# A change to a kernel

A Trainium2 kernel in raw Bass. Each change is traced through the code before it is run; then its result is given, and at the end why.

## The inputs

From the reference program:

~~~python
D_MODEL = 1024
BATCH = 1
SEQ = 512
DEPTH = 2
HEAD_DIM = 64
N_Q_HEADS = 8
N_KV_HEADS = 2
ATTN_WIDTH = N_Q_HEADS * HEAD_DIM
KV_WIDTH = N_KV_HEADS * HEAD_DIM
LRU_HEADS = 4
LRU_WIDTH = LRU_HEADS * HEAD_DIM
CONV_GROUPS = 4
CONV_WIDTH = CONV_GROUPS * HEAD_DIM
MIX_WIDTH = ATTN_WIDTH + LRU_WIDTH + CONV_WIDTH
IN_SPLITS = (ATTN_WIDTH, KV_WIDTH, KV_WIDTH, LRU_WIDTH, LRU_WIDTH, CONV_WIDTH, CONV_WIDTH, CONV_WIDTH)
IN_PROJ_WIDTH = sum(IN_SPLITS)
WINDOW = 128
BLOCK = 128
LRU_CONV_K = 4
SHORT_CONV_K = 3
LRU_C = 8.0
D_FF = ((8 * D_MODEL // 3 + 127) // 128) * 128
N_SUBLAYERS = 3
N_MOD = 3 * N_SUBLAYERS
EPS = 1e-6
NEG_INF = -1e30
GRID_W = 64
CTX_LEN = 256
N_MIXERS = 4
QBLOCK = 128
ROPE_BASE = 10000.0
LN_EPS = 1e-5
RMS_EPS = 1e-6
NEG_INF_2 = -1e30
DEEPNORM_ALPHA = (2.0 * DEPTH) ** 0.25
DEEPNORM_BETA = (8.0 * DEPTH) ** -0.25
MLA_HEADS = 16
MLA_NOPE_DIM = 64
MLA_ROPE_DIM = 32
MLA_V_DIM = 64
MLA_Q_LORA = 384
MLA_KV_LORA = 256
NA_HEADS = 16
NA_ROWS = 8
def setup_inputs(seed=0):
    out = dict(first_inputs(seed))
    for name, value in second_inputs(seed + 1).items():
        if name != "x":
            out[name + "_2"] = value
    return out
def setup_inputs(seed=0):
    import zlib
    import numpy as np
    out = dict(_drawn_inputs(seed))
    spreads = {}
    factors = {'attn_sinks': 2.971,
     'lru_gate_a_b': 8.0,
     'lru_gate_x_b': 8.0,
     'g_final': 2.831,
     'ctx_2': 5.454,
     'ada_b_2': 8.0,
     'ffn_conv_b_2': 37.583,
     'mla_q_norm_2': 8.0,
     'mla_kv_norm_2': 8.0,
     'mla_w_qb_2': 4.497,
     'na_rpb_2': 64.0}
    for name, (base, spread) in spreads.items():
        noise = np.random.default_rng([zlib.crc32(name.encode()), seed]).standard_normal(out[name].shape)
        drawn = base * np.exp(spread * noise) if base else spread * noise
        out[name] = jnp.asarray(drawn.astype(out[name].dtype))
    for name, factor in factors.items():
        out[name] = (out[name] * factor).astype(out[name].dtype)
    return out
~~~

## The kernel

This version passes the check below. Parts that the changes do not touch are left out, as marked.

~~~python
import numpy as np
import concourse.bass as bass
from concourse import mybir
F32 = mybir.dt.float32
F32R = mybir.dt.float32r
ACT = mybir.ActivationFunctionType
ALU = mybir.AluOpType
AX_X = mybir.AxisListType.X
ds = bass.ds
P = 128
D = 1024
S = 512
C = 256
KD = D // P
# ... lines 15 to 17 left out
HALVES = ((0, 12), (12, FC - 12))
# ... lines 19 to 25 left out
NQ, HD = 8, 64
# ... lines 27 to 30 left out
T = C + S
# ... lines 32 to 35 left out
GRID, NA_ROWS, NA_COLS, QC, KC_ = 64, 8, 16, 16, 32
ROWS = S // GRID
WIDE = QC + KC_
BAND = [min(max(j * QC - NA_COLS // 2, 0), GRID - KC_) for j in range(GRID // QC)]
# ... lines 40 to 47 left out
class Chain:
    def __init__(self, eng, sem):
        self.eng, self.sem, self.n = eng, sem, 0
# ... lines 51 to 58 left out
    def loop(self, count, per, body, unroll=0):
        for i in range(unroll):
            body(i, i == count - 1)
        if unroll == count:
            return
        start = self.n - unroll * per
        if count > unroll + 1:
            with self.eng.Fori(unroll, count - 1) as i:
                self.n = start + i * per
                body(i, False)
        self.n = start + (count - 1) * per
        body(count - 1, True)
        assert self.n == start + count * per, (self.n - start - (count - 1) * per, per)
# ... lines 72 to 99 left out
def gu_step(w, half, norm_first, gemv, conv=None, N=S, ctx=False):
    k0, n = HALVES[half]
    wp = weight_panels(w)
    return dict(kind="gu", iters=n // 2, shapes=[(KD, 2 * P)] * 2, n=n, wait_h=norm_first, gemv=gemv, conv=conv, k0=k0, N=N, ctx=ctx,
# ... lines 104 to 113 left out
def dn_step(w, half, gate, gemv, N=S, ctx=False, sums=None):
    k0, nk = HALVES[half]
    wp = weight_panels(w)
    return dict(kind="dn", iters=KD // 2, shapes=[(nk, P)] * 2, nk=nk, gate=gate, gemv=gemv, N=N, ctx=ctx, sums=sums,
                dma=lambda i, j: [(None, wp[:, k0:k0 + nk, ds(j * P + i * (2 * P), P)])],
                totals=dict(down0=KD // 2, down1=KD // 2, **(squares_before_tail(1) if sums == "square" else SUMS[sums])))
def proj_step(dma, gate, gemvs=(), ctx_gate=None, sums=None, order=tuple(range(KD))):
    return dict(kind="proj", iters=2, shapes=[(KD, 2 * P)] * 2, gate=gate, gemvs=list(gemvs), ctx_gate=ctx_gate, sums=sums, order=order, N=S, ctx=False,
                dma=dma, totals=dict(proj0=2, proj1=2, **(squares_before_tail(2) if sums == "square" else SUMS[sums])))
# ... lines 123 to 168 left out
    return dict(kind="mla_in", iters=1, shapes=[(KD, hi - lo) for lo, hi in spans] + [(KD, P)],
                dma=dma,
                totals=dict(low_out=4, low_sq=5, low_sum=2, low_dev=2, low_full=5, low_hi=5, low_lo=5,
                            pe_rot=1, pe_key=1, rope_in=48))
# ... lines 173 to 183 left out
    return dict(kind="mla", iters=n, shapes=[(3, PER * DQ), (2, PER * P)], dma=dma,
                totals=dict(fill_made=11 * n, fill_out=11 * n, q_rot=n,
                            s_made=pairs * n, s_max=units * n, s_exp=units * n, s_shared=units * n,
                            turned0=units * n, turned1=units * n, copied0=units * n, copied1=units * n,
                            s_weighted=pairs * n, s_kept=PER * n))
# ... lines 189 to 194 left out
        kind, n = NA_PANELS[j]
# ... lines 196 to 199 left out
    return dict(kind="na", iters=1, shapes=[(KD, 2 * P)] * len(NA_PANELS), dma=dma,
                totals=dict(fill_made=na_made(32), fill_out=33, bias_in0=PER // 2 * n * 16 * ROWS, bias_in1=PER // 2 * n * 16 * ROWS,
                            bias_made=2 * NA_ALL, na_mask=16, band_in=n * 16 * 4 * ROWS, s_biased=NA_ALL,
                            s_made=NA_ALL, s_max=NA_ALL, s_exp=NA_ALL, turned0=NA_ALL, turned1=NA_ALL,
                            copied0=NA_ALL, copied1=NA_ALL, s_weighted=NA_ALL, s_shared=NA_ALL, s_kept=KD, h_hi=KD, h_ready=KD))
# ... lines 205 to 219 left out
    kind, n = part[0], part[1]
# ... lines 221 to 228 left out
        tot.update(deviation=1)
    if mode == "ln_x":
        tot.update(centred=KD)
# ... lines 232 to 236 left out
        tot.update(x_new=KD)
    if mode in ("rms_h", "mod_h") or then:
        tot.update(h_full=KD, h_hi=KD, h_ready=KD)
    return dict(kind="norm", mode=mode, A=A, B=B, N=N, ctx=ctx, dst=dst, then=then, fused=fused, totals=tot)
# ... lines 241 to 244 left out
        tot.update(half_used=1, half_added=1, squared=2 * n, square_summed=2)
    if g is not None:
        tot.update(x_new=KD)
    return dict(kind="rms", then=then, tail=tail, mods=mods, g=g, totals=tot)
# ... lines 249 to 252 left out
        tot.update(ctx_used=1)
    return dict(kind="ln", tail=tail, A=A, B=B, then=then, totals=tot)
def mods_step(need, lo, hi, plus=(), half=()):
    return dict(kind="mods", need=need, spans=[(lo, hi, lo)] if isinstance(lo, int) else lo, plus=plus, half=half, totals={})
# ... lines 257 to 265 left out
        before = steps[-1] if l else None
# ... lines 267 to 300 left out
    return dict(kind="mixer", iters=1, shapes=[(KD, 2 * P)] * 8, dma=dma, l=l, gemvs=list(gemvs), w=a["w_in"][l],
                totals=dict(in_evac=8, lconv=2, gates_mm=2, gates_r=2, gates_i=2, lru_t=1, lru_m=1, lru_q=1, lru_h=1,
                            gelu=1, y_lru=1, y_sc=1, lam_in=1, lam_exp=1, at_s_read=8, at_s=8, at_max=8, at_exp=8, at_p=8, at_t0=8, at_t1=8, at_pt0=8, at_pt1=8,
                            at_o=8, y_at=4, h_hi=8, h_ready=8, misc_in=160))
# ... lines 305 to 313 left out
def build(nc, a, out, upto=99, probe=False):
# ... lines 315 to 322 left out
    PLAN = plan_block1(a, col)
    PLAN = (PLAN + plan_block2(a, col, PLAN[-1]))[:upto]
    PLAN.append(dict(kind="store", probe=probe, totals=dict(o_tr=4, o_out=4)))
    n_panels, n_gemvs, raw_count = 0, 0, [0, 0]
    for st in PLAN:
        st["shapes"] = st.get("shapes", [])
        st["iters"] = st.get("iters", 0)
        st["p0"] = n_panels
        st["raw0"] = tuple(raw_count)
        st["n_dma"] = [len(st["dma"](0, j)) for j in range(len(st["shapes"]))]
        for j, n in enumerate(st["n_dma"]):
            raw_count[j % 2] += 16 * n * st["iters"]
        n_panels += len(st["shapes"]) * st["iters"]
# ... lines 336 to 339 left out
        n_gemvs += len(st.get("gemvs", ())) + (st["iters"] if st.get("gemv") is not None else 0)
    streams = [st for st in PLAN if st["shapes"]]
    for st, following in zip(streams, streams[1:] + [None]):
        st["following"] = following
    for before, st in zip(PLAN, PLAN[1:]):
        st["pre"] = before if before["kind"] in ("rms", "ln") else None
    totals = Counts()
    for st in PLAN:
# ... lines 348 to 365 left out
    raw = sb("raw", [P, 2, 2048])
    w_hi = sb("w_hi", [P, 2, 2048], F32R)
    w_lo = sb("w_lo", [P, 2, 2048], F32R)
# ... lines 369 to 372 left out
    hid_hi = sb("hid_hi", [P, 12 * S], F32R)
# ... lines 374 to 376 left out
    prod_t = sb("prod_t", [P, 2, S])
# ... lines 378 to 449 left out
    nk = sb("nk", [P, 2, T], at=g_raw_at + 4096)
# ... lines 451 to 463 left out
    ps_g, ps_u, ps_d = ps_all[:, 0:2, :], ps_all[:, 2:4, :], ps_all[:, 4:6, :]
    scaled = ps_all[:, 2:4, 0:HT]
    stats = ps_all[:, 7, :], ps_all[:, 5, :]
    dev_col, r_col, gs_col, ga_col = rstd[:, 0:4], rstd[:, 4:8], rstd[:, 8:8 + KD], rstd[:, 8 + KD:8 + 2 * KD]
    bs_col, gb_col = rstd[:, 40:40 + KD], rstd[:, 48:48 + KD]
    ln_stats = ps_all[:, 5, :], ps_all[:, 7, :]
# ... lines 470 to 476 stand in the diff
    def half(k, h):
        return slice(k * S + h * HT, k * S + (h + 1) * HT)
    def tail_name(t):
        return {"dn": "down", "proj": "proj"}[t["kind"]]
    def tail_bank(t, k, h):
        bank = (5, 4)[h] if t["kind"] == "dn" else (2, 4)[h] + k - (KD - 2)
# ... lines 483 to 487 left out
    def w_view(t, slot, shape):
        nk, n = shape
        return t[:, slot, 0:nk * n].rearrange("p (k n) -> p k n", n=n)
    def ahead(st, i, j, last):
        per = len(st["shapes"])
        if j + 2 < per:
            return st, i, j + 2
        if not last:
            return st, i + 1, j + 2 - per
        f = st["following"]
# ... lines 498 to 503 stand in the diff
        return st["raw0"][j % 2] + i * per + upto
    block_cm = nc.Block()
    block = block_cm.__enter__()
    @block.sync
    def _(sp):
        def load_panel(st, i, j):
            parts = st["dma"](i, j)
            if not (st["p0"] == 0 and isinstance(i, int) and i == 0 and j < 2):
                sp.wait_ge(sem["w_split_lo"], number(st, i, j) - 1)
            for where, ap in parts:
                dst = w_view(raw, j % 2, st["shapes"][j])
# ... lines 515 to 518 left out
                sp.dma_start(dst, ap).then_inc(sem[f"raw_in{j % 2}"], 16)
        def gemv_ap(g, i=0):
# ... lines 521 to 526 left out
            return weight_panels(w[l])[:, :, ds(off + i * GP, GP)]
# ... lines 528 to 535 left out
        def load_biases():
            sp.wait_ge(sem["table_zero"], 1)
            for t in range(2):
                sp.dma_start(table[:, t, 16:47], a["na_rpb_2"][0].rearrange("h m n -> (h m) n")[t * 120:(t + 1) * 120, :]).then_inc(sem["table_in"], 16)
        def spread_biases():
            sp.wait_ge(sem["table_in"], 32)
            for t in range(2):
                for q in range(QC):
                    sp.dma_start(wide[q, t * 120 * WIDE:(t + 1) * 120 * WIDE].rearrange("(m n) -> m n", n=WIDE), table[:, t, 15 - q:15 - q + WIDE]).then_inc(sem["wide_in"], 16)
        early = None
        for st in PLAN:
# ... lines 547 to 556 left out
            elif st["kind"] == "mixer":
# ... lines 558 to 563 left out
                for m, name in enumerate(("lru_gate_a_w", "lru_gate_x_w")):
                    for h in range(4):
                        q = HD * (h % 2)
                        sp.wait_ge(sem["consts"], 5)
# ... lines 568 to 584 left out
            elif st["kind"] == "na":
# ... lines 586 to 593 left out
                def bands(i):
                    sp.wait_ge(sem["fill_out"], b["fill_out"] + (8 * i + 4 if i else 3))
                    for j in range(4):
                        for row in range(ROWS):
                            p0, q0 = (row % 4) * KC_, (row % 2) * GRID + BAND[j]
                            sp.dma_start(nvb[i % 2][p0:p0 + KC_, j, row // 4, :], nv[i % 2][q0:q0 + KC_, 2 + row // 2, :]).then_inc(sem["band_in"], 16)
# ... lines 600 to 602 left out
                sp.wait_ge(sem["wide_in"], 16 * 2 * QC)
# ... lines 604 to 619 left out
            elif st["shapes"] and st["kind"] in ("gu", "dn", "proj", "mla"):
                def one(i, g, loaded=False):
                    for j in range(0 if loaded else len(st["shapes"])):
# ... lines 623 to 633 left out
                if st["kind"] == "proj":
                    one(0, None, st is early)
                    one(1, None)
                    continue
                start = 0
                if st["p0"] == 0:
                    one(0, st.get("gemv"), True)
                    start = 1
                with sp.Fori(start, st["iters"]) as i:
                    one(i, st.get("gemv"))
                if st["p0"] == 0:
# ... lines 645 to 649 left out
        b = PLAN[-1]["base"]
        for t in range(4):
            sp.wait_ge(sem["o_out"], b["o_out"] + t + 1)
            sp.dma_start(out[0].rearrange("(t p) n -> p t n", p=P)[:, t, :], x_out[:, t, :]).then_inc(sem["stored"], 16)
        sp.wait_ge(sem["stored"], 64)
        sp.wait_ge(sem["wide_in"], 16 * 2 * QC)
    @block.gpsimd
    def _(pool):
        pool.memset(mean_m[:, :], 1.0 / D).then_inc(sem["consts"], 1)
        pool.memset(ones[:, :], 1.0).then_inc(sem["consts"], 1)
        pool.memset(eps[:, 0:1], EPS_RMS).then_inc(sem["consts"], 1)
        pool.memset(eps[:, 1:2], EPS_LN).then_inc(sem["consts"], 1)
        pool.memset(gate_w[:, :, :, :], 0.0).then_inc(sem["consts"], 1)
        pool.memset(table[:, :, :], 0.0).then_inc(sem["table_zero"], 1)
        def split_lo(target):
# ... lines 665 to 670 stand in the diff
        def h_low(b, n, k, N, full, to):
            hi, lo = to
            pool.wait_ge(sem["h_hi"], b["h_hi"] + n + 1)
            nc.gpsimd.tensor_tensor(lo[:, k * N:(k + 1) * N], full, hi[:, k * N:(k + 1) * N].bitcast(F32),
                                    ALU.subtract).then_inc(sem["h_ready"], 1)
        split_lo((streams[0], 0, 0))
        split_lo((streams[0], 0, 1))
        for st in PLAN:
# ... lines 679 to 684 left out
            elif st["kind"] == "mixer":
                for j in range(6):
                    split_lo(ahead(st, 0, j, True))
                order = [(4, lt[:, 0, :]), (5, lt[:, 1, :]), (6, sxt[:, 0, :]), (7, sxt[:, 1, :])] + [(i, mq[:, i, :]) for i in range(4)]
                for j in (6, 7):
                    split_lo(ahead(st, 0, j, True))
# ... lines 691 to 698 left out
            elif st["kind"] == "mla_in":
                for j in range(4):
                    split_lo(ahead(st, 0, j, True))
                for k in range(5):
                    pool.wait_ge(sem["low_hi"], b["low_hi"] + k + 1)
                    nc.gpsimd.tensor_tensor(low_lo[:, k, :], low[:, k, :], low_hi[:, k, :].bitcast(F32), ALU.subtract).then_inc(sem["low_lo"], 1)
            elif st["kind"] == "na":
# ... lines 706 to 720 left out
                for j in range(2):
                    split_lo(ahead(st, 0, j, True))
                for u in range(NA_ALL):
                    if u + 2 < NA_ALL:
                        made(u + 2)
                    for part in na_fill(u) or ():
                        if na_ends(part):
                            split_lo(ahead(st, 0, na_panel(part), True))
# ... lines 729 to 731 left out
            elif st["kind"] in ("gu", "dn", "proj", "mla"):
                inner = st.get("inner")
                context = st["kind"] == "dn" and inner and inner["ctx"]
                def one(i, last):
                    for j in range(len(st["shapes"])):
                        split_lo(ahead(st, i, j, last))
# ... lines 738 to 740 left out
                Chain(pool, sem["pool_chain"]).loop(st["iters"], 0, one, unroll=st["iters"] if context else 0)
    def rms_act(st, b, act, split_hi_part):
# ... lines 743 to 754 left out
        def high(n):
            h, k = n // KD, n % KD
            act.wait_ge(sem["h_full"], b["h_full"] + n + 1)
            c0 = st["then"][1] + k
            nc.scalar.activation(h_hi[:, half(k, h)], scaled[:, n % 2, :], ACT.Identity, bias=modc[:, c0:c0 + 1]).then_inc(sem["h_hi"], 1)
        act.wait_ge(sem["consts"], 5)
# ... lines 761 to 766 left out
        follow = tail and ahead(tail, tail["iters"] - 1, 1, True)
        for n in range(2 * KD):
            high(n)
# ... lines 770 to 773 left out
            if tail and n in (3, 6):
                split_hi_part(follow, n // 6)
    def ln_act(st, b, act, split_hi):
# ... lines 777 to 785 left out
        def high(n):
            h, k = n // KD, n % KD
            act.wait_ge(sem["h_full"], b["h_full"] + n + 1)
            nc.scalar.activation(h_hi[:, half(k, h)], scaled[:, n % 2, :], ACT.Identity, bias=bs_col[:, k:k + 1]).then_inc(sem["h_hi"], 1)
# ... lines 790 to 794 left out
        split_hi(ahead(tail, 1, 1, True))
        deviation(0)
        for n in range(2 * KD):
            high(n)
# ... lines 799 to 805 left out
    def mixer_act(st, b, act, split_hi):
        l = st["l"]
        dest = [lx[:, :, :], lg[:, :, :], sct[:, :, :], sxt[:, :, :], sbt[:, :, :], None, mq[:, 0:2, :], mq[:, 2:4, :]]
        def evac(j):
            act.wait_ge(sem["panel_used"], st["p0"] + j + 1)
# ... lines 811 to 816 left out
            split_hi(ahead(st, 0, j, True))
# ... lines 818 to 840 left out
        ins.then_inc(sem["act_chain"], 1)
# ... lines 842 to 846 left out
        def high(n, k, full):
            nc.scalar.activation(h_hi[:, k * S:(k + 1) * S], full, ACT.Copy).then_inc(sem["h_hi"], 1)
# ... lines 849 to 881 left out
    def mla_in_act(st, b, act, split_hi):
# ... lines 883 to 897 left out
        for j in range(3):
            act.wait_ge(sem["panel_used"], st["p0"] + j + 1)
# ... lines 900 to 905 left out
        act.wait_ge(sem["panel_used"], st["p0"] + 4)
# ... lines 907 to 915 left out
        nc.scalar.activation(kr[:, 0:C], low_pe[:, 0:C], ACT.Copy).then_inc(sem["act_chain"], 1)
# ... lines 917 to 926 left out
    def mla_act(st, b, act, split_hi):
        def fill_out(i, name, bank):
            if name is None or name == "rotated":
                return
            if name == "k_odd":
                act.wait_ge(sem["panel_used"], st["p0"] + 2 * i + 2)
# ... lines 933 to 987 left out
        for u in range(U):
# ... lines 989 to 998 left out
            if n in (2, 3):
                split_hi(ahead(st, i, n - 2, i == PASSES - 1))
        keep(U - 1)
    def na_act(st, b, act, split_hi):
        permuted = dict(j=GRID // QC, q=QC)
        def fill_out(f, bank):
# ... lines 1005 to 1007 left out
            if na_ends(parts[-1]):
                act.wait_ge(sem["panel_used"], st["p0"] + na_panel(parts[-1]) + 1)
# ... lines 1010 to 1015 left out
            else:
                for m, part in enumerate(parts):
                    part_ps, c = ps[:, m * C:(m + 1) * C], part[1] % 2
                    if part[0] == "q":
                        ins = nc.scalar.activation(nq[:, c, :].rearrange("p (j r q) -> p r j q", **permuted), ps.rearrange("p (r j q) -> p r j q", **permuted),
                                                   ACT.Copy, scale=HD ** -0.5)
                    elif part[0] == "k":
                        ins = nc.scalar.activation(nk[:, c, C:T], ps, ACT.Copy)
                    elif part[0] == "kc":
                        ins = nc.scalar.activation(nk[:, c, 0:C], part_ps, ACT.Copy)
                    else:
                        ins = nc.scalar.activation(nv[c][:, part[2], :], part_ps, ACT.Copy)
# ... lines 1028 to 1046 left out
        def high(k):
            act.wait_ge(sem["s_kept"], b["s_kept"] + k + 1)
            nc.scalar.activation(h_hi[:, k * S:(k + 1) * S], on_lat[:, k, :], ACT.Copy).then_inc(sem["h_hi"], 1)
        for f, bank in enumerate(NA_BANKS):
            if f == 4:
                split_hi(ahead(st, 0, 0, True))
            fill_out(f, bank)
        split_hi(ahead(st, 0, 1, True))
        exps(0)
        fill_out(NA_FIRST, 7)
        for u in range(NA_ALL):
# ... lines 1058 to 1063 left out
            for part in na_fill(u) or ():
                if na_ends(part):
                    split_hi(ahead(st, 0, na_panel(part), True))
            if u >= 25:
                high(u - 25)
        keep(NA_ALL - 1)
        high(KD - 1)
# ... lines 1071 to 1080 stand in the diff
            nc.scalar.activation(w_view(w_hi, j % 2, st["shapes"][j]), w_view(raw, j % 2, st["shapes"][j]),
                                 ACT.Copy).then_inc(sem["w_split_hi"], 1)
        def split_hi_part(target, part):
            st, i, j = target
            k0, k1 = part * (KD // 2), (part + 1) * (KD // 2)
            if part == 0:
                act.wait_ge(sem[f"raw_in{j % 2}"], raw_need(st, i, j))
                act.wait_ge(sem["panel_used"], number(st, i, j) - 1)
            ins = nc.scalar.activation(w_view(w_hi, j % 2, st["shapes"][j])[:, k0:k1, :], w_view(raw, j % 2, st["shapes"][j])[:, k0:k1, :], ACT.Copy)
            if part:
                ins.then_inc(sem["w_split_hi"], 1)
# ... lines 1092 to 1096 left out
        def norm_deviation(st):
            b, N = st["base"], st["N"]
            act.wait_ge(sem["square_summed"], b["square_summed"] + 1)
            nc.scalar.activation(rstd[:, 0:N], ps_s[:, 0:N], ACT.Sqrt, bias=eps[:, 1:2]).then_inc(sem["deviation"], 1)
# ... lines 1101 to 1104 left out
        for st in PLAN:
# ... lines 1106 to 1108 left out
            if st["kind"] == "load":
# ... lines 1110 to 1121 left out
                split_hi((streams[0], 0, 0))
                split_hi((streams[0], 0, 1))
# ... lines 1124 to 1127 left out
            elif st["kind"] == "norm":
                buf, N = src(st)
                if st["mode"] != "mod_h":
# ... lines 1131 to 1144 left out
                    act.wait_ge(sem["consts"], 5)
# ... lines 1146 to 1149 left out
                        nc.scalar.activation(dst_of(st)[0][:, k * N:(k + 1) * N], full_t[:, k % 2, 0:N], ACT.Copy).then_inc(sem["h_hi"], 1)
            elif st["kind"] == "rms":
                rms_act(st, b, act, split_hi_part)
            elif st["kind"] == "ln":
                ln_act(st, b, act, split_hi)
            elif st["kind"] == "gu":
# ... lines 1156 to 1165 stand in the diff
                        nc.scalar.activation(gate_t[:, :, 0:N], ps_g[:, :, 0:N], ACT.Silu).then_inc(sem["g_read"], 1)
                        split_hi(ahead(st, i, 1, last))
                    else:
                        wc, bc = st["conv"]
                        for c in range(2):
                            cc = st["k0"] + i * 2 + c
                            ins = nc.scalar.activation(gate_t[:, c, 0:N], ps_g[:, c, 0:N], ACT.Identity,
                                                       scale=colv[:, ds(wc + 2 * FC + st["k0"] + FC + c + i * 2, 1)], bias=colv[:, ds(bc + FC + st["k0"] + c + i * 2, 1)])
                        ins.then_inc(sem["g_affine"], 1)
                        act.wait_ge(sem["g_conv"], b["g_conv"] + i + 1)
                        nc.scalar.activation(gate_t[:, :, 0:N], gate_t[:, :, 0:N], ACT.Silu).then_inc(sem["g_read"], 1)
                        split_hi(ahead(st, i, 1, last))
                        act.wait_ge(sem["panel_used"], p0 + i * 2 + 2)
                        act.wait_ge(sem["hid_lo"], hl + i)
                        for c in range(2):
# ... lines 1181 to 1194 stand in the diff
                inner = st.get("inner")
                def one(i, last):
                    for j in range(len(st["shapes"])):
                        if st["sums"] in ("square", "ln") and last and j == 1:
                            break
                        split_hi(ahead(st, i, j, last))
                        if st["sums"] == "square":
# ... lines 1202 to 1204 left out
                            for c in range(per):
                                w = ds(i * (2 * per * N) + (j * per + c) * N, N)
                                nc.scalar.activation(squares.rearrange("p k n -> p (k n)")[:, w], v[:, w], ACT.Square).then_inc(sem["squared"], 1)
                    if inner and inner["ctx"]:
                        if i == 0:
                            norm_deviation(inner)
# ... lines 1211 to 1220 left out
                ch.loop(st["iters"], 0, one, unroll=st["iters"] if inner else 0)
            elif st["kind"] == "mixer":
                mixer_act(st, b, act, split_hi)
            elif st["kind"] == "mla_in":
                mla_in_act(st, b, act, split_hi)
            elif st["kind"] == "mla":
                mla_act(st, b, act, split_hi)
            elif st["kind"] == "na":
                na_act(st, b, act, split_hi)
# ... lines 1230 to 1232 left out
                    nc.scalar.activation(h_hi[:, k * S:(k + 1) * S], (o_lat if st["ctx"] else on_lat)[:, k, :], ACT.Copy).then_inc(sem["h_hi"], 1)
# ... lines 1234 to 1240 left out
    def mixer_pe(st, b, pe, reduce_gemv, triple, first_panel):
        for j in range(8):
            pair = (ps_g, ps_u)[j % 2]
            pe.wait_ge(sem["w_split_lo"], st["p0"] + j + 1)
            if j >= 2:
                pe.wait_ge(sem["in_evac"], b["in_evac"] + j - 1)
            whi, wlo = (w_view(t, j % 2, st["shapes"][j]) for t in (w_hi, w_lo))
            if j == 0:
                first_panel(st, [pair[:, c, :] for c in range(2)]).then_inc(sem["panel_used"], 1)
# ... lines 1250 to 1263 left out
            ins.then_inc(sem["panel_used"], 1)
# ... lines 1265 to 1278 left out
        def scores(h):
            i, g = h // 2, h % 2
            pr = slice(g * HD, (g + 1) * HD)
# ... lines 1282 to 1284 left out
            for n in range(4):
                q = mq[pr, i, n * P:(n + 1) * P]
                o = pair[:, n // 2, (n % 2) * 2 * P:(n % 2 + 1) * 2 * P]
                if n == 0:
                    ins = nc.tensor.matmul(o[:, P:2 * P], q, mk[pr, 0:P], start=True, stop=True)
                else:
                    ins = nc.tensor.matmul(o, q, mk[pr, (n - 1) * P:(n + 1) * P], start=True, stop=True)
# ... lines 1292 to 1328 left out
    def mla_in_pe(st, b, pe, triple, first_panel, sum_half, spread_half):
# ... lines 1330 to 1338 left out
        for j in range(4):
            pe.wait_ge(sem["w_split_lo"], st["p0"] + j + 1)
            if j >= 2:
                pe.wait_ge(sem["low_out"], b["low_out"] + j - 1)
            whi, wlo = (w_view(t, j % 2, st["shapes"][j]) for t in (w_hi, w_lo))
            if j == 0:
# ... lines 1345 to 1354 left out
                first_panel(st, [bank for bank, c0, c1, c in plans[j]]).then_inc(sem["panel_used"], 1)
# ... lines 1356 to 1366 left out
            ins.then_inc(sem["panel_used"], 1)
# ... lines 1368 to 1373 left out
    def mla_pe(st, b, pe, triple):
        lows = lambda k, s: [t[:, k, s] for t in (low_hi, low_lo)]
        lat, ctx_s = slice(C, T), slice(0, C)
        p0 = st["p0"]
        def chunk(o, j, cc, s):
            whi, wlo = (w_view(t, j, st["shapes"][j]) for t in (w_hi, w_lo))
            at, nk = ((0, 3), (3, 2))[j]
# ... lines 1381 to 1390 left out
        def fill(i, name, bank):
# ... lines 1392 to 1395 left out
            if name == "q_rope":
                pe.wait_ge(sem["w_split_lo"], p0 + 2 * i + 1)
# ... lines 1398 to 1406 left out
            elif name in ("k_even", "k_odd"):
                if name == "k_even":
                    pe.wait_ge(sem["w_split_lo"], p0 + 2 * i + 2)
# ... lines 1410 to 1412 left out
            elif name == "ctx_odd":
                chunk(ps[:, 0:C], 0, cols(1), ctx_s).then_inc(sem["panel_used"], 1)
# ... lines 1415 to 1419 left out
            ins.then_inc(sem["panel_used" if name == "k_odd" else "fill_made"], 1)
# ... lines 1421 to 1511 left out
    def na_pe(st, b, pe, triple, sum_squares):
        p0 = st["p0"]
        def fill(f, bank):
# ... lines 1515 to 1517 left out
            for m, part in enumerate(parts):
                panel = na_panel(part)
                pe.wait_ge(sem["w_split_lo"], p0 + panel + 1)
# ... lines 1521 to 1536 left out
                if na_ends(part):
                    ins.then_inc(sem["panel_used"], 1)
# ... lines 1539 to 1607 left out
    def _(pe):
        def reduce_gemv(g, i=0, slot=0):
            pe.wait_ge(sem["gemv_done"], g + i + 1)
            for h in range(2):
                part = lambda t: accs[slot][:, t, h * P:(h + 1) * P]
# ... lines 1613 to 1618 left out
        def sums_of(st, b, i, name, last=False):
# ... lines 1620 to 1666 left out
        def rms_pe(st):
# ... lines 1668 to 1673 left out
            pe.wait_ge(sem["w_split_lo"], last + 1)
# ... lines 1675 to 1678 left out
            dn = tail["kind"] == "dn"
# ... lines 1680 to 1682 left out
            for h in range(2):
# ... lines 1684 to 1698 left out
                ins.then_inc(sem["panel_used" if h else "half_used"], 1)
        def ln_pe(st):
            b, tail = st["base"], st["tail"]
            last = tail["p0"] + 3
            gemvs = half_of(tail["gemvs"], 1)
            mean_of = lambda k, h: nc.tensor.matmul(ps_s[:, h * HT:(h + 1) * HT], mean_m[:, :], x[:, half(k, h)], start=(k == 0), stop=(k == KD - 1))
            pe.wait_ge(sem["w_split_lo"], last + 1)
# ... lines 1706 to 1709 left out
            whi, wlo = (w_view(t, 1, tail["shapes"][1]) for t in (w_hi, w_lo))
            for h in range(2):
# ... lines 1712 to 1735 left out
                ins.then_inc(sem["panel_used" if h else "half_used"], 1)
# ... lines 1737 to 1758 left out
        def first_panel(st, banks, j=0):
            pre = st["pre"]
            nb = pre["base"]
            whi, wlo = (w_view(t, j, st["shapes"][j]) for t in (w_hi, w_lo))
# ... lines 1763 to 1790 left out
        pe.wait_ge(sem["consts"], 5)
        for st in PLAN:
# ... lines 1793 to 1822 left out
            elif kind == "context":
                pe.wait_ge(sem["c_rows_in"], 16)
                pe.wait_ge(sem["product"], b["product"])
# ... lines 1826 to 1839 left out
                    sum_means(st)
                if st["mode"] == "ln_x":
                    pe.wait_ge(sem["centred"], b["centred"] + KD)
                if "squared" in st["totals"]:
                    sum_squares(st)
            elif kind == "gu":
                N, p0 = st["N"], st["p0"]
# ... lines 1847 to 1853 stand in the diff
                        pe.wait_ge(sem[read], b[read] + i)
                        whi, wlo = (w_view(t, j, st["shapes"][j]) for t in (w_hi, w_lo))
                        if st["pre"] and isinstance(i, int) and i == 0 and j == 0:
                            first_panel(st, [bank[:, c, :] for c in range(2)]).then_inc(sem["panel_used"], 1)
                            continue
# ... lines 1859 to 1864 stand in the diff
                                ins = triple(bank[:, c, 0:N], whi[:, k, cc], wlo[:, k, cc], *m, k == 0, k == KD - 1)
                        ins.then_inc(sem["panel_used"], 1)
                        if inner and j == 0 and isinstance(i, int) and i == 0:
                            pe.wait_ge(sem["centred"], inner["base"]["centred"] + KD)
                            sum_squares(inner)
                    if st["gemv"] is not None:
                        reduce_gemv(st["gemv"], i)
                if st["pre"]:
                    one(0, False)
                    with pe.Fori(1, st["iters"]) as i:
                        one(i, False)
                else:
                    Chain(pe, None).loop(st["iters"], 0, one, unroll=1 if inner else 0)
            elif kind == "dn":
                N, p0, nk = st["N"], st["p0"], st["nk"]
# ... lines 1880 to 1891 stand in the diff
                        if st["sums"] == "square" and last:
                            break
                    if st["gemv"] is not None:
                        reduce_gemv(st["gemv"], i)
                    if inner and inner["ctx"] and i == 0:
                        pe.wait_ge(sem["centred"], inner["base"]["centred"] + KD)
# ... lines 1898 to 1900 left out
                if st["sums"] is None or st["sums"] == "square":
                    Chain(pe, None).loop(st["iters"], 0, one, unroll=st["iters"] if inner and inner["ctx"] else 0)
                else:
                    one(0, False)
                    one(1, False)
                    sums_of(st, b, 0, "down")
                    with pe.Fori(2, st["iters"]) as i:
                        one(i, False)
                        sums_of(st, b, i - 1, "down")
                    sums_of(st, b, st["iters"] - 1, "down", True)
            elif kind == "proj":
                p0 = st["p0"]
                def one(i, gemvs):
                    for j, bank in enumerate((ps_g, ps_u)):
                        pe.wait_ge(sem["w_split_lo"], p0 + i * 2 + j + 1)
                        pe.wait_ge(sem[f"proj{j}"], b[f"proj{j}"] + i)
                        whi, wlo = (w_view(t, j, st["shapes"][j]) for t in (w_hi, w_lo))
# ... lines 1918 to 1938 left out
                        ins.then_inc(sem["panel_used"], 1)
# ... lines 1940 to 1945 left out
                for i in range(2):
                    one(i, half_of(st["gemvs"], i))
# ... lines 1948 to 1955 left out
            elif kind == "store":
                for n in ("down0", "down1", "x_new", "x_in", "proj0", "proj1", "h_ready", "s_kept", "low_lo"):
                    if b[n] and not (n == "x_new" and n in PLAN[-2]["totals"]):
                        pe.wait_ge(sem[n], b[n])
                for k in range(KD):
                    if "x_new" in PLAN[-2]["totals"]:
# ... lines 1962 to 1980 left out
    def rms_dve(st, b, dve, ch):
# ... lines 1982 to 1984 left out
        def add_half(h):
# ... lines 1986 to 1988 left out
            else:
                dve.wait_ge(sem["panel_used"], tail["p0"] + 2 * tail["iters"])
# ... lines 1991 to 2007 left out
        def low_part(n):
            h, k = n // KD, n % KD
            dve.wait_ge(sem["h_hi"], b["h_hi"] + n + 1)
            V.scalar_tensor_tensor(h_lo[:, half(k, h)], scaled[:, n % 2, :], modc[:, shift + k:shift + k + 1], h_hi[:, half(k, h)].bitcast(F32),
                                   ALU.add, ALU.subtract).then_inc(sem["h_ready"], 1)
# ... lines 2013 to 2040 left out
    def ln_dve(st, b, dve, ch):
# ... lines 2042 to 2045 left out
        def add_half(h):
            if h == 0:
                dve.wait_ge(sem["half_used"], b["half_used"] + 1)
            else:
                dve.wait_ge(sem["panel_used"], tail["p0"] + 4)
# ... lines 2051 to 2055 left out
        def centre(n):
# ... lines 2057 to 2061 left out
            V.tensor_tensor(v, v, ps_s[:, h * HT:(h + 1) * HT], ALU.subtract).then_inc(sem["centred"], 1)
# ... lines 2063 to 2073 left out
        def low_part(n):
            h, k = n // KD, n % KD
            dve.wait_ge(sem["h_hi"], b["h_hi"] + n + 1)
            V.scalar_tensor_tensor(h_lo[:, half(k, h)], scaled[:, n % 2, :], bs_col[:, k:k + 1], h_hi[:, half(k, h)].bitcast(F32),
                                   ALU.add, ALU.subtract).then_inc(sem["h_ready"], 1)
# ... lines 2079 to 2119 left out
        ins = nc.vector.tensor_tensor(squares[:, 0, :], squares[:, 0, :], squares[:, k, :], ALU.add)
# ... lines 2121 to 2124 left out
    def mixer_dve(st, b, dve, ch, mix_gemv):
# ... lines 2126 to 2180 left out
        def soften(h):
# ... lines 2182 to 2190 left out
            for n in (2, 3):
                last = V.scalar_tensor_tensor(att[:, q, n, :], pair[:, 1, (n - 2) * 2 * P:(n - 1) * 2 * P], HD ** -0.5, alibi[:, head, :], ALU.mult, ALU.add)
# ... lines 2193 to 2230 left out
    def conv_taps(st, b, i, dve, ch):
        N, p0 = st["N"], st["p0"]
# ... lines 2233 to 2354 left out
    def _(dve):
        ch = Chain(dve, sem["dve_chain"])
        def gemv(g, slot=0, i=0, count=None, ahead=0):
            dve.wait_ge(sem[f"gemv_in{slot}"], count)
            if not (isinstance(i, int) and g + i - ahead <= 0):
                dve.wait_ge(sem["gemv_reduced"], g + i - ahead)
# ... lines 2361 to 2379 left out
        def centre(st):
            b, (buf, N) = st["base"], src(st)
            dve.wait_ge(sem["mean_summed"], b["mean_summed"] + (0 if st["fused"] else 1))
            for k in range(KD):
                v = buf[:, k * N:(k + 1) * N]
                nc.vector.tensor_tensor(v, v, ps_s[:, 0:N], ALU.subtract).then_inc(sem["centred"], 1)
# ... lines 2386 to 2399 left out
        def inner_low(st, k):
            b, N = st["base"], st["N"]
            dve.wait_ge(sem["h_hi"], b["h_hi"] + k + 1)
            nc.vector.tensor_tensor(h_lo[:, k * N:(k + 1) * N], full_t[:, k % 2, 0:N], h_hi[:, k * N:(k + 1) * N].bitcast(F32),
                                    ALU.subtract).then_inc(sem["h_ready"], 1)
        n_gemv = [0, 0]
        for st in PLAN:
# ... lines 2407 to 2410 left out
            if kind == "load":
                dve.wait_ge(sem["c_act"], 1)
                dve.wait_ge(sem["consts"], 5)
# ... lines 2414 to 2423 left out
            elif kind == "norm":
# ... lines 2425 to 2429 left out
                if mode == "ln_x":
                    dve.wait_ge(sem["mean_summed"], b["mean_summed"] + (0 if st["fused"] else 1))
                    for k in range(KD):
                        v = buf[:, k * N:(k + 1) * N]
                        nc.vector.tensor_tensor(v, v, ps_s[:, 0:N], ALU.subtract).then_inc(sem["centred"], 1)
# ... lines 2435 to 2457 left out
            elif kind == "gu":
                N, p0, hh = st["N"], st["p0"], b["hid_hi"]
                per_g = 0 if st["gemv"] is None else (15 if st["gemv"] >= G_ADA else 8)
                start0 = n_gemv[0]
                def one(i, last):
# ... lines 2463 to 2467 left out
                    dve.wait_ge(sem["panel_used"], p0 + i * 2 + 2)
                    dve.wait_ge(sem["hid_hi"], hh + i)
                    other = ps_u[:, :, 0:N] if st["conv"] is None else prod_t[:, :, 0:N]
                    nc.vector.tensor_tensor(prod_t[:, :, 0:N], gate_t[:, :, 0:N], other, ALU.mult).then_inc(sem["product"], 1)
                    dve.wait_ge(sem["hid_hi"], hh + i + 1)
                    w = ds(i * (2 * N), 2 * N)
                    nc.vector.tensor_tensor(hid_lo[:, w].rearrange("p (c n) -> p c n", c=2), prod_t[:, :, 0:N],
                                            hid_hi[:, w].rearrange("p (c n) -> p c n", c=2).bitcast(F32), ALU.subtract).then_inc(sem["hid_lo"], 1)
# ... lines 2476 to 2480 left out
            elif kind == "dn":
                N, p0 = st["N"], st["p0"]
# ... lines 2483 to 2488 left out
                def one(i, last):
                    if per_g:
                        gemv(st["gemv"], 0, i, start0 + 16 + i * 16)
                    for j in range(2):
                        dve.wait_ge(sem["panel_used"], p0 + i * 2 + j + 1)
                        v = buf[:, ds(i * (2 * N) + j * N, N)]
                        nc.vector.scalar_tensor_tensor(v, ps_d[:, j, 0:N], modc[:, ds(st["gate"] + j + i * 2, 1)], v, ALU.mult, ALU.add).then_inc(sem[f"down{j}"], 1)
# ... lines 2496 to 2525 left out
                for j in range(2):
                    dve.wait_ge(sem[f"down{j}"], b[f"down{j}"] + st["iters"] - (1 if st["sums"] == "square" and j else 0))
            elif kind == "proj":
                p0 = st["p0"]
                def one(i, last):
                    gemvs = half_of(st["gemvs"], i)
                    for j, bank in enumerate((ps_g, ps_u)):
# ... lines 2533 to 2538 left out
                        dve.wait_ge(sem["panel_used"], p0 + i * 2 + j + 1)
# ... lines 2540 to 2552 left out
                for j in range(2):
                    dve.wait_ge(sem[f"proj{j}"], b[f"proj{j}"] + st["iters"] - (1 if st["sums"] in ("square", "ln") and j else 0))
# ... lines 2555 to 2616 left out
~~~

## The check

Each version is built for the chip and then run in the instruction-level simulator with its race detector on. The run must end, and the outputs must be finite and agree with the reference within bounds. A version can fail by a data race, a semaphore race, a deadlock, NaN or inf, wrong values, a read of memory that it has not written, or a refusal by the build. The simulator fills memory that was never written with NaN and refuses most reads of bytes that still belong to an earlier tile.

## Change 1, to the kernel above

~~~diff
--- before.py
+++ after.py
@@ -470,7 +470,8 @@
     ps_mod, ps_s = ps_all[:, 6, :], ps_all[:, 7, :]
     names = sorted(set(totals.at) | {"raw_in0", "raw_in1", "w_split_hi", "w_split_lo", "panel_used",
                                      "gemv_in0", "gemv_in1", "gemv_done", "gemv_reduced", "rows_in", "const_in", "x_rows_in", "c_rows_in",
-                                     "consts", "act_chain", "dve_chain", "pool_chain", "stored", "table_in", "table_zero", "wide_in"})
+                                     "consts", "act_chain", "dve_chain", "pool_chain", "stored", "table_in", "table_zero", "wide_in",
+                                     "part_used", "w_part_hi", "w_part_lo"})
     sem = {n: nc.alloc_semaphore(n) for n in names}
     def src(st):
         return (hc, C) if st["ctx"] else (x, S)
@@ -498,6 +499,12 @@
         return (f, 0, j + 2 - per) if f is not None else None
     def number(st, i, j):
         return st["p0"] + i * len(st["shapes"]) + j
+    ctx_first = next(st["p0"] for st in PLAN if st["kind"] == "gu" and st["ctx"])
+    def in_parts(st):
+        return st["kind"] in ("gu", "dn") and st["ctx"]
+    def part_view(t, st, j, part):
+        nk = st["shapes"][j][0] // 2
+        return w_view(t, j % 2, st["shapes"][j])[:, part * nk:(part + 1) * nk, :]
     def raw_need(st, i, j):
         per = 16 * sum(st["n_dma"][j % 2::2])
         upto = 16 * sum(st["n_dma"][j % 2:j + 1:2])
@@ -665,6 +672,12 @@
             if target is None:
                 return
             st, i, j = target
+            if in_parts(st):
+                pool.wait_ge(sem["w_part_hi"], number(st, i, j) + 1 - ctx_first)
+                nc.gpsimd.tensor_tensor(part_view(w_lo, st, j, 0), part_view(raw, st, j, 0), part_view(w_hi, st, j, 0).bitcast(F32), ALU.subtract).then_inc(sem["w_part_lo"], 1)
+                pool.wait_ge(sem["w_split_hi"], number(st, i, j) + 1)
+                nc.gpsimd.tensor_tensor(part_view(w_lo, st, j, 1), part_view(raw, st, j, 1), part_view(w_hi, st, j, 1).bitcast(F32), ALU.subtract).then_inc(sem["w_split_lo"], 1)
+                return
             pool.wait_ge(sem["w_split_hi"], number(st, i, j) + 1)
             v = lambda t: w_view(t, j % 2, st["shapes"][j])
             nc.gpsimd.tensor_tensor(v(w_lo), v(raw), v(w_hi).bitcast(F32), ALU.subtract).then_inc(sem["w_split_lo"], 1)
@@ -1071,10 +1084,27 @@
     @block.scalar
     def _(act):
         ch = Chain(act, sem["act_chain"])
+        def split_first(target):
+            st, i, j = target
+            n = number(st, i, j)
+            act.wait_ge(sem[f"raw_in{j % 2}"], raw_need(st, i, j))
+            if st["kind"] == "gu" and isinstance(i, int) and i == 0:
+                act.wait_ge(sem["panel_used"], n - 1)
+            else:
+                act.wait_ge(sem["part_used"], n - 1 - ctx_first)
+            nc.scalar.activation(part_view(w_hi, st, j, 0), part_view(raw, st, j, 0), ACT.Copy).then_inc(sem["w_part_hi"], 1)
+        def split_second(target):
+            st, i, j = target
+            act.wait_ge(sem["panel_used"], number(st, i, j) - 1)
+            nc.scalar.activation(part_view(w_hi, st, j, 1), part_view(raw, st, j, 1), ACT.Copy).then_inc(sem["w_split_hi"], 1)
         def split_hi(target):
             if target is None:
                 return
             st, i, j = target
+            if in_parts(st):
+                split_first(target)
+                split_second(target)
+                return
             act.wait_ge(sem[f"raw_in{j % 2}"], raw_need(st, i, j))
             if not (st["p0"] == 0 and isinstance(i, int) and i == 0 and j < 2):
                 act.wait_ge(sem["panel_used"], number(st, i, j) - 1)
@@ -1156,10 +1186,21 @@
                 N = st["N"]
                 p0, pr, hl = st["p0"], b["product"], b["hid_lo"]
                 inner = st.get("inner")
+                def high(i):
+                    act.wait_ge(sem["product"], pr + i + 1)
+                    nc.scalar.activation(hid_hi[:, ds(i * (2 * N), 2 * N)].rearrange("p (c n) -> p c n", c=2), prod_t[:, :, 0:N],
+                                         ACT.Copy).then_inc(sem["hid_hi"], 1)
                 def one(i, last):
-                    split_hi(ahead(st, i, 0, last))
-                    if inner and isinstance(i, int) and i == 0:
-                        norm_deviation(inner)
+                    follow = ahead(st, i, 0, last)
+                    if st["ctx"]:
+                        split_first(follow)
+                        if inner and isinstance(i, int) and i == 0:
+                            norm_deviation(inner)
+                        if not (isinstance(i, int) and i == 0):
+                            high(i - 1)
+                        split_second(follow)
+                    else:
+                        split_hi(follow)
                     act.wait_ge(sem["panel_used"], p0 + i * 2 + 1)
                     act.wait_ge(sem["product"], pr + i)
                     if st["conv"] is None:
@@ -1181,14 +1222,15 @@
                             ins = nc.scalar.activation(prod_t[:, c, 0:N], ps_u[:, c, 0:N], ACT.Identity,
                                                        scale=colv[:, ds(wc + 2 * FC + st["k0"] + c + i * 2, 1)], bias=colv[:, ds(bc + st["k0"] + c + i * 2, 1)])
                         ins.then_inc(sem["u_affine"], 1)
-                    act.wait_ge(sem["product"], pr + i + 1)
-                    nc.scalar.activation(hid_hi[:, ds(i * (2 * N), 2 * N)].rearrange("p (c n) -> p c n", c=2), prod_t[:, :, 0:N],
-                                         ACT.Copy).then_inc(sem["hid_hi"], 1)
+                    if not st["ctx"]:
+                        high(i)
                 if inner:
                     act.wait_ge(sem["h_ready"], inner["base"]["h_ready"])
                     for k in range(KD):
                         norm_squares(inner, k)
-                ch.loop(st["iters"], 0, one, unroll=1 if inner else 0)
+                ch.loop(st["iters"], 0, one, unroll=1 if st["ctx"] else 0)
+                if st["ctx"]:
+                    high(st["iters"] - 1)
             elif st["kind"] in ("dn", "proj"):
                 N, name, per = st["N"], {"dn": "down", "proj": "proj"}[st["kind"]], KD // 2 // st["iters"]
                 v = src(st)[0]
@@ -1847,7 +1889,10 @@
                 inner = st.get("inner")
                 def one(i, last):
                     for j, bank in enumerate((ps_g, ps_u)):
-                        pe.wait_ge(sem["w_split_lo"], p0 + i * 2 + j + 1)
+                        if st["ctx"]:
+                            pe.wait_ge(sem["w_part_lo"], p0 + i * 2 + j + 1 - ctx_first)
+                        else:
+                            pe.wait_ge(sem["w_split_lo"], p0 + i * 2 + j + 1)
                         if st is streams[2] and j == 1:
                             pe.wait_ge(sem["hc_in"], KD)
                         read = ("g_read", "product")[j]
@@ -1859,6 +1904,9 @@
                         for k in range(KD):
                             if st["wait_h"] and j == 0 and not st["pre"]:
                                 pe.wait_ge(sem["h_ready"], b["h_ready"] - KD + k + 1)
+                            if st["ctx"] and k == KD // 2:
+                                ins.then_inc(sem["part_used"], 1)
+                                pe.wait_ge(sem["w_split_lo"], p0 + i * 2 + j + 1)
                             m = [t[:, k * N:(k + 1) * N] for t in ((c1_hi, c1_lo) if st["ctx"] else (h_hi, h_lo))]
                             for c in range(2):
                                 cc = slice(c * P, (c + 1) * P)
@@ -1880,12 +1928,18 @@
                 inner = st.get("inner")
                 def one(i, last):
                     for j in range(2):
-                        pe.wait_ge(sem["w_split_lo"], p0 + i * 2 + j + 1)
+                        if st["ctx"]:
+                            pe.wait_ge(sem["w_part_lo"], p0 + i * 2 + j + 1 - ctx_first)
+                        else:
+                            pe.wait_ge(sem["w_split_lo"], p0 + i * 2 + j + 1)
                         pe.wait_ge(sem[f"down{j}"], b[f"down{j}"] + i)
                         whi, wlo = (w_view(t, j, st["shapes"][j]) for t in (w_hi, w_lo))
                         for k in range(nk):
                             if j == 0 and k % 2 == 0:
                                 pe.wait_ge(sem["hid_lo"], b["hid_lo"] - (nk - k) // 2 + 1)
+                            if st["ctx"] and k == nk // 2:
+                                ins.then_inc(sem["part_used"], 1)
+                                pe.wait_ge(sem["w_split_lo"], p0 + i * 2 + j + 1)
                             m = [t[:, k * N:(k + 1) * N] for t in (hid_hi, hid_lo)]
                             ins = triple(ps_d[:, j, 0:N], whi[:, k, :], wlo[:, k, :], *m, k == 0, k == nk - 1)
                         ins.then_inc(sem["panel_used"], 1)
~~~

### Trace

1. The hunks in order.
 - Names: semaphores `part_used`, `w_part_hi` and `w_part_lo` are added.
 - Helpers: `ctx_first`, `in_parts` and `part_view` (half of a panel along k).
 - Pool `split_lo`: context panels are written to `w_lo` in two halves.
 - ACT: `split_first` and `split_second` write halves of `w_hi`; `split_hi` calls both.
 - ACT gu: for context steps `high` (prod_t to hid_hi) moves into the next trip, between the halves. `norm_deviation` moves under `if st["ctx"]`, and the unroll condition becomes ctx.
 - PE gu and dn: context panels start on `w_part_lo`, raise `part_used` mid-panel, then wait `w_split_lo`.

2. Sizes. D_FF is 2816, so FC is 22 and the halves are 12 and 10. A gu panel is 8 x 256 = 2048 elements, halved at k=4, element 1024. A dn panel is 12 x 128 = 1536, halved at element 768, or 10 x 128 = 1280, halved at 640. Both counts are even, so `[...][0] // 2` drops nothing, and PE's `nk // 2` is 6 or 5, which matches.

3. Counting. Let r be the panel number less `ctx_first`. The r-th context panel raises each of the three new semaphores once. Pool waits `w_part_hi >= r+1`, PE waits `w_part_lo >= r+1`, and ACT waits `part_used >= r-1`, meaning the first half of panel r-2 has been read. This holds if context panels are numbered without a gap. The plan lines are left out. No printed line puts another stream among them, and PE's `first_panel` branch, which skips `part_used`, needs a preceding rms or ln, whose printed code works on x's halves.

4. Does a first half overwrite weights still in use when the panel shape changes? From gu to dn on one slot, dn's first half writes elements 0..767 or 0..639, while PE may still read gu's second half, 1024..2047. These are disjoint. From dn to gu, gu's first half is 0..1023 and dn's second half begins at 768 or 640, so they would overlap. That case is caught by `if st["kind"] == "gu" and isinstance(i, int) and i == 0: act.wait_ge(sem["panel_used"], n - 1)`, since `ahead` returns `(f, 0, ...)` with integer 0. Within one step the halves match.

5. Is `part_used` a real completion? It is attached to the last matmul `triple` returned before the midpoint. The Trainium skill's TensorE page says matmuls start and complete in program order and that an increment on the last one is sound. So both w_hi and w_lo first halves are read by then. Another wait, on h_ready or hid_lo, may be emitted before `ins.then_inc(...)`, but the increment belongs to the instruction object `ins`, not to the wait.

6. `w_lo` and `raw`. Pool's first write waits `w_part_hi`, raised by ACT after the `part_used` wait, so PE's old reads are ordered before it. Its second write waits `w_split_hi`, raised after `panel_used >= n-1`. SP refills raw only on `w_split_lo >= n-1`, which Pool raises with the second half, after both ACT reads and both Pool reads of that slot. Pool's first-half read of w_hi precedes `w_part_lo`, then PE, then `part_used`, then ACT's next write. Every operand is in SBUF, as GpSimd requires.

7. Delayed `high`, run by hand for a context gu with 6 trips. Trip 0 on ACT: `split_first` of panel 2 waits `part_used >= 1`; no high; `split_second` waits panel 0 complete; Silu; panel 3 split in both halves. DVE makes product 0 after panel 1, then waits hid_hi 1. Trip 1 on ACT: `split_first` of panel 4 waits `part_used >= 3`, which is PE's first half of panel 2. That needs g_read 1 and w_part_lo 3, both due from trip 0. Then `high(0)` waits product 1, which is available, and releases DVE to hid_lo 1. PE's panel 3 waits product 1, not hid_lo. No cycle. A middle trip, i=3: `high(2)` waits product `pr+3`, and DVE's product 3 waits hid_hi `hh+3`, raised by that very `high(2)`. So prod_t is read before DVE's product 3 rewrites it.

8. Last trip, i=5: `ahead` gives dn panels 0 and 1. Their second halves wait for gu panels 10 and 11, which depend on nothing past product 5. Then `high(5)` runs after the loop, DVE raises hid_lo 6, and dn's k loop waits `b["hid_lo"] - (nk-k)//2 + 1`, ending at the full count. Indices 0..4 come from trips 1..5 and 5 from the tail, so all six columns of hid_hi are written.

9. Could DVE's later stop starve SP or PE through gemv? DVE stalls after product i until ACT has the raw panel (i+2,0). SP's printed loop loads a trip's panels first, so before that it has dealt with gemv i+1 at most. DVE's gemv i+1 lies beyond the stall, but freeing a buffer for loading i+1 needs only gemv i. The lines placing gemv (2463 to 2467, 623 to 633) are left out; nothing printed closes a cycle.

10. Old hid_hi reads: gu's second context half writes hid_hi column 0 only after its product 0, hence after `panel_used` covers the preceding dn's panels. This is ordered.

11. `norm_deviation` moved. For a context gu it still runs in trip 0, now after `split_first`, which needs only PE's first half of panel 0. PE then completes panel 0 and sum_squares. That raises square_summed before ACT needs panel 0's `panel_used`; PE does not wait on `deviation` there. For a non-context gu carrying `inner`, the call would vanish and anything waiting on `deviation` would hang. The assignment of `inner` is left out. A non-context gu reads h_hi throughout, so a fused x norm beside it would overwrite its own input, while context gu reads c1_hi; a context norm is served by the printed dn path. This points to `inner` only on context gu.

12. Context dn. Its first halves wait `part_used` for the same slot two panels back, as in step 3; PE's mid-panel wait on `w_split_lo` needs ACT's `split_second`, which waits only on panel r-2. At the entry to the next gu the full `panel_used` wait applies. Accumulation into ps_d is only paused.

13. Weighing: the riskiest new access is dn's first half over gu weights still being read, closed by 768 < 1024 together with `part_used`; the reverse direction is closed by the `i == 0` guard. What remains open is plan contiguity and where `inner` sits, both unseen, with a hang the likely form if either fails. The forecast is a pass.

Verdict before the run: it passes the check (chance of passing: 83 in 100).

### Result

The version passed the check. It also gave the right result on a Trainium2 chip.

## Why change 1 passed

A near version failed with a data race:

~~~text
RaceCondition: Single-core race (core 0)
WRITE(w_hi_54) without proper synchronization with prior op READ(w_hi_54) which is PE instruction #15298, but this WRITE is only synchronized with PE instructions through #15296.
Prior Instruction I-19400 :  PE Matmult out=[dt.float32@ps_all_set+2048:[[4096, 128], [1, 256]]] in=[dt.float32r@hid_lo_59_set+1536:[[6144, 128], [1, 256]], dt.float32r@w_hi_54_set+768:[[4096, 128], [1, 128]]] start_tensor_calc=False stop_tensor_calc=False tile_size=(128, 128) tile_position=(0, 0) 
[cut]
~~~

From that version to this one:

~~~diff
--- before.py
+++ after.py
@@ -1089,5 +1089,5 @@
             n = number(st, i, j)
             act.wait_ge(sem[f"raw_in{j % 2}"], raw_need(st, i, j))
-            if isinstance(n, int) and n < ctx_first + 2:
+            if st["kind"] == "gu" and isinstance(i, int) and i == 0:
                 act.wait_ge(sem["panel_used"], n - 1)
             else:
~~~

The weak spot is the change of panel shape from context dn to the next context gu. `split_first` writes k rows 0 to 3 of a gu panel, elements 0 to 1023 of a slot. A 12-row dn panel has its second half at 768 to 1535, a 10-row one at 640 to 1279. `part_used` rises once PE has done only the first half, so it leaves the overlap unprotected. The line `if st["kind"] == "gu" and isinstance(i, int) and i == 0:` sends both first panels of every context gu to `panel_used`, which covers the whole old panel.

The near version tested `n < ctx_first + 2`, true only for the first context gu. The message names the earlier read: PE #15298, `hid_lo_59_set+1536` with row length 256 (k = 6), `w_hi_54_set+768` (slot 0, k = 6), and `ps_all_set+2048` (bank 4, `ps_d` with j = 0). That is a dn panel's second half. The write is synchronized only through #15296, likely the last matmul of k = 5, where `part_used` is raised when nk is 12. The message does not print the writer; it is likely the first half of panel 0 of the second context gu. The rule comes from the code: a half-panel count protects only where the new half and the old half still in use are disjoint.

The trace in hindsight. The forecast was right. Step 4 decided it: it found that gu's 0 to 1023 meets dn's 768 or 640 onward and quoted the guard that the near version lacks. Recounted: FC is 22, halves 12 and 10, dn panels 1536 and 1280 elements, six gu trips in the first half, `part_used` at 1 and 3 for panels 2 and 4.

Steps 3, 9 and 11 rested on left-out lines: panel numbering without a gap, where gemv sits, and which gu carries `inner`. The passing run settles that none of them made the built kernel race or hang. Step 5's reliance on in-order matmul completion comes from the TensorE page, and the chip run gave the right result.

To carry over. When a buffer is released by halves and successive users cut it at different elements, compare the element ranges at each change of shape, in both directions, and check that the guard covers every such change and not just the first.
